# A change to a kernel

A Trainium2 kernel in Tile. Each change is traced through the code before it is run; then its result is given, and at the end why.

## The inputs

From the reference program:

~~~python
D_MODEL = 1024
BATCH = 1
SEQ = 1024
DEPTH = 2
N_MIXERS = 2
N_MLSTM_LAYERS = (DEPTH + 1) // 2
N_CONV_LAYERS = DEPTH // 2
MLSTM_INNER = 2 * D_MODEL
MLSTM_HEADS = 4
MLSTM_HEAD_DIM = MLSTM_INNER // MLSTM_HEADS
QKV_BLOCK = 4
MLSTM_CONV = 4
CHUNK = 64
CONF_KERNEL = 31
D_FF = 2816
FFN_CONV = 3
EPS = 1e-6
kernel_name = "hybrid_mlstm_conformer_convffn_adaln"
_first_inputs = setup_inputs
_narrow_inputs = setup_inputs
~~~

The reference program's inputs, by name, type and shape:

~~~text
x: float32 [1, 1024, 1024]
c: float32 [1, 1024]
ada_w: float32 [2, 1024, 6144]
ada_b: float32 [2, 6144]
norm_mix_g: float32 [2, 1024]
norm_ffn_g: float32 [2, 1024]
final_g: float32 [1024]
mlstm_w_up: float32 [1, 1024, 4096]
mlstm_conv_w: float32 [1, 4, 2048]
mlstm_conv_b: float32 [1, 2048]
mlstm_wq: float32 [1, 512, 4, 4]
mlstm_wk: float32 [1, 512, 4, 4]
mlstm_wv: float32 [1, 512, 4, 4]
mlstm_w_if: float32 [1, 6144, 8]
mlstm_b_if: float32 [1, 8]
mlstm_ln_w: float32 [1, 2048]
mlstm_skip: float32 [1, 2048]
mlstm_w_down: float32 [1, 2048, 1024]
conf_w_pw1: float32 [1, 1024, 2048]
conf_b_pw1: float32 [1, 2048]
conf_dw_w: float32 [1, 31, 1024]
conf_dw_b: float32 [1, 1024]
conf_ln_g: float32 [1, 1024]
conf_ln_b: float32 [1, 1024]
conf_w_pw2: float32 [1, 1024, 1024]
conf_b_pw2: float32 [1, 1024]
ffn_w_up: float32 [2, 1024, 5632]
ffn_conv_w: float32 [2, 3, 5632]
ffn_conv_b: float32 [2, 5632]
ffn_w_down: float32 [2, 2816, 1024]
~~~

## The kernel

This version passes the check below. Parts that the changes do not touch are left out, as marked.

~~~python
from contextlib import ExitStack
from itertools import chain
import concourse.bass as bass
import concourse.tile as tile
from concourse import mybir
from concourse._compat import with_exitstack
F32 = mybir.dt.float32
F32R = mybir.dt.float32r
AF = mybir.ActivationFunctionType
ALU = mybir.AluOpType
PSUM = bass.MemoryType.PSUM
DRAM = bass.MemoryType.DRAM
P = 128
D = 1024
S = 1024
DEPTH = 2
KB = D // P
HS = 512
NHALF = S // HS
INNER = 2048
IB = INNER // P
HEADS = 4
CB = IB // HEADS
DH = INNER // HEADS
NJ = S // P
FF = 2816
FB = FF // P
MK = 4
CK = 31
FK = 3
# ... lines 31 to 72 left out
def trunk(ctx, tc, a):
    nc = tc.nc
    v, sc, gp, pe = nc.vector, nc.scalar, nc.gpsimd, nc.tensor
    dma = nc.sync.dma_start
    main = ctx.enter_context(tc.tile_pool(name="main", bufs=1))
    hpool = ctx.enter_context(tc.tile_pool(name="hpool", bufs=16))
    wpool = ctx.enter_context(tc.tile_pool(name="wpool", bufs=3))
    tpool = ctx.enter_context(tc.tile_pool(name="tpool", bufs=4))
    psum = ctx.enter_context(tc.tile_pool(name="psum", bufs=8, space=PSUM))
    dpool = ctx.enter_context(tc.tile_pool(name="dpool", bufs=1, space=DRAM))
    def phase(name, bufs=1, side=None):
        return tc.tile_pool(name=name, bufs=bufs, side=side, reuse_waits="tile")
    uid = [0]
    def nm(s):
        uid[0] += 1
        return f"{s}_{uid[0]}"
    def ps(shape=(P, HS)):
        return psum.tile(list(shape), F32, tag="ps", name=nm("ps"), padded_shape=[P, HS])
    def t512(dt=F32, tag="t512"):
        return tpool.tile([P, HS], dt, tag=tag, name=nm(tag))
# ... lines 93 to 96 left out
    def pv(name, *idx):
        o, w = PAR[name]
        i = 0
        dims = {
            "ada_b": (DEPTH, 48),
            "gmix": (DEPTH, KB),
            "gffn": (DEPTH, KB),
            "mcw": (MK, IB),
            "fcw": (DEPTH, FK, 2 * FB),
            "fcb": (DEPTH, 2 * FB),
            "dww": (CK, KB),
        }.get(name, (w,))
        for n, k in zip(dims, idx):
            i = i * n + k
        left = 1
        for n in dims[len(idx):]:
            left *= n
            i *= n
        return par[:, o + i : o + i + left]
    def cv(name):
        o, w = CON[name]
        return con[:, o : o + w]
    ones = main.tile([P, P], F32, name="ones")
    gp.memset(ones, 1.0)
# ... lines 121 to 127 stand in the diff
    def raw_tile():
        return wpool.tile([P, 1024], F32, tag="raw", name=nm("raw"))
    def ada_block(layer, b):
        crep, pool, bufs = ada_
        w = pool.tile([P, D], F32, tag="ada", name=nm("ada"), bufs=bufs)
        dma(w, a["ada"][layer, b])
        v.scalar_tensor_tensor(w, w, 1.0, crep, ALU.mult, ALU.mult, accum_out=mod[:, layer, b : b + 1])
        v.tensor_tensor(mod[:, layer, b : b + 1], mod[:, layer, b : b + 1], pv("ada_b", layer, b), ALU.add)
    def scale_of(layer, which, k0, k1):
        g = pv("gmix" if which == 0 else "gffn", layer)
        b = 24 * which + 8
        v.scalar_tensor_tensor(
            sclA[:, layer, which, k0:k1], mod[:, layer, b + k0 : b + k1], 1.0, g[:, k0:k1], ALU.add, ALU.mult
        )
    def ada_part(layer, part):
        for k in range(KB):
            ada_block(layer, 8 * part + k)
        if part in (1, 4):
            scale_of(layer, part // 3, 0, KB)
# ... lines 147 to 165 stand in the diff
            )
    def proj(w, acts):
        o = ps()
        for k in range(len(acts)):
            proj_k(o, w, acts, k, len(acts))
        return o
    def inverse_rms(total):
        r = t512()
        sc.activation(r, total, AF.Sqrt, scale=1.0 / D, bias=epst)
# ... lines 175 to 186 left out
    def htile():
        return hpool.tile([P, 2, HS], F32R, tag="h", name=nm("h"))
    class Norm:
        def __init__(self, x, layer, which):
            self.x, self.layer, self.which = x, layer, which
            self.acts = [[], []]
            self.r = [None, None]
        def affine(self, k):
            layer, which = self.layer, self.which
            b = 24 * which + k
            return sclA[:, layer, which, k : k + 1], mod[:, layer, b : b + 1]
        def stats(self, h):
            if self.r[h] is None:
                self.r[h] = rms_scale(self.x, h * HS)
        def apply(self, h, k):
            if k < len(self.acts[h]):
                return
            A, sh = self.affine(k)
            t = t512()
            v.scalar_tensor_tensor(t, self.x[:, k, h * HS : (h + 1) * HS], A, self.r[h], ALU.mult, ALU.mult)
            hl = htile()
            sc.activation(hl[:, 0], t, AF.Identity, bias=sh)
            v.scalar_tensor_tensor(hl[:, 1], t, sh, hl[:, 0].bitcast(F32), ALU.add, ALU.subtract)
            self.acts[h].append(hl)
        def prepare(self, h):
# ... lines 212 to 217 stand in the diff
            if h:
                for k in range(0, KB, 2):
                    dma(self.x[:, k : k + 2, sl], a["x"][:, k : k + 2, sl])
            o = ps()
            for k in range(KB):
                s = t512()
                sc.activation(s, self.x[:, k, sl], AF.Square)
                if not h:
                    pe.matmul(o, ones, s, start=k == 0, stop=k == KB - 1)
                elif k:
                    gp.tensor_tensor(acc, acc, s, ALU.add)
                else:
                    acc = s
            if h:
                pe.matmul(o, ones, acc, start=True, stop=True)
            self.r[h] = inverse_rms(o)
        def apply(self, h, k):
            if h == 0:
                ada_block(0, 8 + k)
                ada_block(0, k)
                scale_of(0, 0, k, k + 1)
            A, sh = self.affine(k)
            xs = self.x[:, k, h * HS : (h + 1) * HS]
            (v, gp)[h].tensor_tensor(xs, xs, self.r[h], ALU.mult)
            hl = htile()
            sc.activation(hl[:, 0], xs, AF.Identity, scale=A, bias=sh)
            sc.activation(xs, xs, AF.Identity, scale=A, bias=sh)
            (v, gp)[h].tensor_tensor(hl[:, 1], xs, hl[:, 0].bitcast(F32), ALU.subtract)
            self.acts[h].append(hl)
    class Ready:
        def __init__(self, make):
            self.acts = [[], []]
            self.make = make
        def stats(self, h):
            pass
        def apply(self, h, k):
            self.acts[h].append(self.make(h, k))
    class Weights:
        def __init__(self, srcs):
            self.srcs = list(srcs)
            self.tiles = []
        def load(self, n, **kw):
            while len(self.tiles) < min(n, len(self.srcs)):
                self.tiles.append(load_weight(self.srcs[len(self.tiles)], **kw))
        def get(self, i):
            self.load(i + 2)
            return self.tiles[i]
    SKEW = 3
    def up_stream(ws, src, n, lead=3, both=False):
        ws.load(lead)
        first = [ws.tiles[i] for i in range(lead)]
        os = [[ps() for _ in range(lead)] for h in range(NHALF)]
        def lead_step(h, k, who=range(lead)):
            for i in who:
                if 0 <= k < KB:
                    proj_k(os[h][i], first[i], src.acts[h], k, KB)
        src.stats(0)
        if both:
            for k in range(KB + SKEW):
                for h, q in ((0, k), (1, k - SKEW)):
                    if 0 <= q < KB:
                        src.apply(h, q)
                        lead_step(h, q)
                if k == 0:
                    src.stats(1)
        else:
            for k in range(KB + SKEW):
                if k < KB:
                    src.apply(0, k)
                lead_step(0, k, range(lead - 1))
                lead_step(0, k - SKEW, range(lead - 1, lead))
                if k == 2:
                    src.stats(1)
            for k in range(KB):
                src.apply(1, k)
                lead_step(1, k)
        order = [(i, h) for h in range(NHALF) for i in range(lead)]
        if both:
            order.sort()
            order += [(lead, h) for h in range(NHALF)]
            for h in range(NHALF):
                os[h].append(proj(ws.get(lead), src.acts[h]))
        for i, h in order:
            yield i, h, os[h][i]
        for i in range(lead + both, n):
            w = ws.get(i)
            for h in range(NHALF):
                yield i, h, proj(w, src.acts[h])
    def conv_tile(pool, nk):
        u = pool.tile([P, nk - 1 + S], F32, tag="u", name=nm("u"), bufs=3)
        gp.memset(u[:, : nk - 1], 0.0)
        return u
    def causal_conv(pool, u, o, h, taps, bias, nk, bufs):
        c0 = h * HS
        sc.copy(u[:, nk - 1 + c0 : nk - 1 + c0 + HS], o)
        c = pool.tile([P, HS], F32, tag="c", name=nm("c"), bufs=bufs)
        sc.activation(c, o, AF.Identity, scale=taps[nk - 1], bias=bias)
        for i in range(nk - 2, -1, -1):
            v.scalar_tensor_tensor(c, u[:, i + c0 : i + c0 + HS], taps[i], c, ALU.mult, ALU.add)
        return c
# ... lines 318 to 379 stand in the diff
        hn_d = [dpool.tile([P, S], F32, name=f"hn_d{j}") for j in range(IB)]
        v_d = [dpool.tile([NJ, P, DH], F32, name=f"v_d{h}") for h in range(HEADS)]
        rows_d = dpool.tile([2, HEADS, S], F32, name="rows_d")
        if True:
            m4 = keep.tile([P, 2, IB, 4], F32, name="m4")
            biases = keep.tile([P, HEADS, NJ, NJ], F32, name="biases")
            vmean = keep.tile([P, HEADS, NJ], F32, name="vmean")
            mask4 = cv("mask4")
            g2 = k1.tile([P, IB, 9], F32, name="g2")
            g1r = k1.tile([P, 2, IB, 8], F32R, name="g1r")
            gst = [k1.tile([P, P], F32R, name=f"gst{i}") for i in range(2)]
            for g in gst:
                gp.memset(g.bitcast(F32), 0.0)
            grow = k1.tile([16, S], F32, name="grow")
# ... lines 394 to 400 stand in the diff
            with phase("m0", 1) as mp:
                wxt = mp.tile([P, IB * 4 * 4 + 3 * IB * 8 * 4], F32, name="wxt")
                dma(wxt, a["wx"])
                wkx = wxt[:, : IB * 16].rearrange("p (j i o) -> p j i o", j=IB, i=4)
                wif = [
                    wxt[:, IB * 16 + n * IB * 32 : IB * 16 + (n + 1) * IB * 32].rearrange(
                        "p (j g o) -> p j g o", j=IB, g=8
# ... lines 408 to 410 left out
                wq = pv("wq").rearrange("p (j o) -> p j o", j=IB)
# ... lines 412 to 418 left out
                g1 = mp.tile([P, IB, 8], F32, name="g1", bufs=1)
# ... lines 420 to 434 left out
            with ExitStack() as es:
                mp = es.enter_context(phase("m1", 2))
                def post(j, u, xc, xr):
# ... lines 438 to 440 left out
                    for h in range(NHALF):
                        sl = slice(h * HS, (h + 1) * HS)
# ... lines 443 to 458 left out
                    hd, jj = divmod(j, CB)
# ... lines 460 to 501 left out
                def gates():
# ... lines 503 to 522 left out
                    R = HEADS * NJ
# ... lines 524 to 575 left out
                    kt = gpool.tile([1, HEADS, NJ * NJ], F32, name="kt", bufs=1)
                    v.memset(kt, 0.0)
                    for d in range(1, NJ):
# ... lines 579 to 581 left out
                        src = kt[:, :, d - 1 : d - 1 + step * (n - 1) + 1 : step]
# ... lines 583 to 592 left out
                    at = gpool.tile([P, R], F32, name="gat", bufs=1)
# ... lines 594 to 617 left out
            with phase("m2", 2) as mp:
                spilled = (hn_d, xc_d, sz_d)
                early = {}
                def tail(n):
                    early[n, 0] = gated(n, 0, spilled, htile())
                    early[n, 1] = gated(n, 1, spilled, htile())
# ... lines 624 to 626 left out
                stream = up_stream(Weights(a["mdown"][m] for m in range(KB)), Ready(ready), KB, 2)
                stream = chain([next(stream)], stream)
                finish()
        return stream, spilled
    def attention(mp, xc_d, v_d, hn_d, rows_d, m4, biases, vmean, tail):
# ... lines 632 to 634 left out
        def load_keys(hd):
            xr, ms = [], []
            for cc in range(CB):
# ... lines 638 to 647 left out
                r = raw_tile()
                dma(r, xc_d[j])
                ts = [htile() for _ in range(NHALF)]
                for h, t in enumerate(ts):
                    split(r[:, h * HS : (h + 1) * HS], t[:, 0], t[:, 1])
                xr.append(ts)
            heads[hd] = [xr, ms, None]
        def load_values(hd):
            vr = []
            for I2 in range(NJ // 2):
                r = raw_tile()
# ... lines 659 to 673 stand in the diff
            c0 = hf * HS
            mr = mp.tile([P, HS], F32, tag="mr", name=nm("mr"))
            dma(mr, rows_d[0, hd : hd + 1, c0 : c0 + HS].broadcast_to([P, HS]))
            grep = mp.tile([P, HS], F32, tag="grep", name=nm("grep"))
            dma(grep, rows_d[1, hd : hd + 1, c0 : c0 + HS].broadcast_to([P, HS]))
            mdg = mp.tile([P, nJ, P], F32, tag="mdg", name=nm("mdg"))
            v.tensor_tensor(
# ... lines 681 to 683 left out
                ALU.add,
# ... lines 685 to 697 left out
        def scores(hd, hf, I):
# ... lines 699 to 714 left out
            for J in range(vlo // P, nJ):
                Jg = nJ * hf + J
                src = un["mdg"][:, J, :] if Jg == I else un["mr"][:, J * P : (J + 1) * P]
# ... lines 718 to 728 left out
            else:
                acc = un["acc"][:, vlo:]
                gp.tensor_tensor(acc, acc, w[:, vlo:], ALU.add)
            un["pt"][I] = pt
        def values(hd, hf, I):
            vr = heads[hd][2]
            un = units[hd, hf]
            _, tlo = span(hf, I)
            if I == 0:
                un["num"] = [ps() for _ in range(CB)]
            pt = un["pt"].pop(I)
            for cc in range(CB):
# ... lines 741 to 747 stand in the diff
                    )
        def evacuate(hd, hf):
            un = units[hd, hf]
            sq = un["sq"] = t512()
            un["nsb"] = []
            for cc in range(CB):
                t = mp.tile([P, HS], F32, tag="nsb", name=nm("nsb"), bufs=4)
                sc.copy(t, un["num"][cc])
                un["nsb"].append(t)
                s = sq if cc == 0 else t512()
                sc.activation(s, t, AF.Square)
# ... lines 759 to 778 left out
        LAG = 2
# ... lines 780 to 782 left out
        done = None
        for n in range(len(items) + LAG):
            if n < len(items):
                scores(*items[n])
            if n + 2 < len(items):
                hd, hf, I = items[n + 2]
# ... lines 789 to 796 left out
            if n >= LAG:
                hd, hf, I = items[n - LAG]
                values(hd, hf, I)
                if done:
                    finish(*done)
                    done = None
                if I == nJ * (hf + 1) - 1:
                    evacuate(hd, hf)
                    done = (hd, hf)
        return lambda: finish(*done)
    def gated(j, h, spilled, t):
        hn_d, xc_d, sz_d = spilled
        sl = slice(h * HS, (h + 1) * HS)
# ... lines 810 to 815 left out
        sc.activation(xc, xc, AF.Identity, scale=pv("skip", j))
# ... lines 817 to 820 left out
    def mlstm_down(stream, spilled, following):
        L = 0
        x = x_[0]
        gate = lambda m: mod[:, L, 16 + m : 17 + m]
        for k in range(KB):
            dma(x[:, k, :], a["x"][:, k, :])
        with phase("m3", 15) as mp:
            g = [[], []]
            def gate_next(h):
                t = mp.tile([P, 2, HS], F32R, tag="go", name=nm("go"))
                g[h].append(gated(KB + len(g[h]), h, spilled, t))
            for i, h, o in stream:
                residual(o, gate(i), i, h * HS)
                if h and i:
                    gate_next(0)
            gate_next(0)
            for h in range(NHALF):
                for m in range(KB):
                    o = proj(load_weight(a["mdown"][KB + m]), g[h])
                    if h and m == 1:
                        following()
# ... lines 842 to 848 stand in the diff
        ws = Weights([a["pw1"][b] for b in order + tail] + [a["pw2"][m] for h in range(NHALF) for m in range(KB)])
        stream = up_stream(ws, normed, len(order), 2)
        stream = chain([next(stream)], stream)
# ... lines 852 to 858 stand in the diff
        gb2 = yp.tile([P, KB], F32, name="gb2")
        mus = [yp.tile([P, HS], F32, name=f"cmu{h}") for h in range(NHALF)]
        sqs = [yp.tile([P, HS], F32, name="csq0"), None]
        v.tensor_tensor(gb2, mod[:, L, 16:24], pv("bpw2"), ALU.mult)
        def natural(j, h):
            y = ys[j][:, h * HS : (h + 1) * HS]
            if j in ON_PE:
# ... lines 866 to 921 left out
        with phase("conf", 2) as cp:
# ... lines 923 to 932 left out
            def conv_pe(j, U):
                w = raw_tile()[:, : 4 * 36].rearrange("p (g i) -> p g i", i=36)
                dma(w, a["w4"][:, 4 * ON_PE.index(j) : 4 * ON_PE.index(j) + 4])
                taps = cp.tile([P, 2, 4, 36], F32R, tag="w4r", name=nm("w4r"))
# ... lines 937 to 945 left out
            def conv_pe_group(j, u4, taps, g):
                G = 4 * j + g
# ... lines 948 to 985 left out
            def conv_pe_half(j, h):
# ... lines 987 to 989 left out
                for g in range(4):
                    G = 4 * j + g
# ... lines 992 to 1007 left out
                    for q in range(4):
                        sc.activation(
# ... lines 1010 to 1012 left out
                            bias=dwb4[32 * q : 32 * q + 32, G : G + 1],
                        )
                add_sum(j, h)
            def conv_dve(j, u, h, part):
                c0 = h * HS
                y = ys[j][:, c0 : c0 + HS]
                if part == 0:
                    sc.activation(
# ... lines 1021 to 1023 left out
                        scale=pv("dww", CK - 1, j),
                        bias=pv("dwb", j),
# ... lines 1026 to 1032 left out
            os, us, later, slow = {}, {}, [], []
            for i, h, o in stream:
# ... lines 1035 to 1041 left out
                if j in ON_PE:
# ... lines 1043 to 1047 left out
                    s4 = sg.rearrange("p (n r) -> p n r", r=4)
# ... lines 1049 to 1060 left out
                if h == NHALF - 1:
                    if j in ON_PE:
                        u4, taps = conv_pe(j, us[j])
# ... lines 1064 to 1086 left out
            def middle():
                for _ in square_sum(0):
                    pass
                conv_pe_half(p7, 0)
            glu_half(p6, 1, middle)
            first = mean_and_scale(0)
            next(first)
            glu_half(p7, 1, lambda: next(first))
            conv_pe_half(p6, 1)
            for k in range(KB // 2):
# ... lines 1097 to 1108 stand in the diff
        n0 = len(order) + len(tail)
        ws.load(n0 + lead)
        os = [ps() for _ in range(lead)]
        squares, rest = square_sum(1), mean_and_scale(1)
        next(squares)
        for k in range(KB):
            if k >= KB // 2:
                layer_norm(0, k)
            next(squares, None)
            for i in range(lead):
# ... lines 1119 to 1121 left out
        for h in range(NHALF):
            for m in range(KB):
                w = ws.get(n0 + h * KB + m)
                o = os[m] if not h and m < lead else proj(w, s8[h])
                if h and m == 1:
                    following()
                residual(o, mod[:, L, 16 + m : 17 + m], m, h * HS)
                if not h and m >= lead - 1:
                    next(rest, None)
                    if m > lead:
# ... lines 1132 to 1138 stand in the diff
    crep = mk1.tile([P, D], F32, name="crep")
    dma(crep, a["crep"])
    sc.activation(crep, crep, AF.Silu)
    es_x0 = ExitStack()
    xp = es_x0.enter_context(phase("x0"))
    x0 = xp.tile([P, KB, S], F32, name="x0")
    ada_[:] = crep, xp, 5
    for k in range(0, KB, 2):
        dma(x0[:, k : k + 2, :HS], a["x"][:, k : k + 2, :HS])
# ... lines 1148 to 1174 stand in the diff
    def col(t):
        t = t.reshape(-1, t.shape[-1])
        return t.reshape(t.shape[0], -1, P).transpose(2, 0, 1).reshape(P, -1)
    def blocks(w):
        k, m = w.shape
        return w.reshape(k // P, P, m // P, P).transpose(2, 1, 0, 3).reshape(m // P, P, k)
    def small(w):
        return w.reshape(IB, P, 4).transpose(1, 0, 2).reshape(P, IB * 4)
    parts = {
# ... lines 1184 to 1213 left out
    dw = np.zeros((CK + 9, D), np.float32)
    dw[5 : 5 + CK] = f["conf_dw_w"][0]
    w4 = np.stack([dw[r : r + 36] for r in range(4)]).reshape(4, 36, 32, 32)
    dwb4 = np.broadcast_to(f["conf_dw_b"][0].reshape(32, 32).T, (4, 32, 32)).reshape(P, 32)
    mask32 = (np.arange(P)[:, None] % 32 == np.arange(32)[None]).astype(np.float32)
    dwb4 = np.concatenate([dwb4, mask32], axis=1)
    wk = f["mlstm_wk"][0]
    wkx = np.broadcast_to(wk.reshape(IB, 32, 1, 16), (IB, 32, 4, 16)).reshape(IB, P, 16)
    wide = [wkx.transpose(1, 0, 2).reshape(P, -1)]
# ... lines 1223 to 1228 stand in the diff
        "par": par,
        "con": con,
        "wk": small(wk).reshape(P, IB, 4),
        "wx": np.concatenate(wide, axis=1),
        "w4": w4.transpose(0, 3, 2, 1).reshape(P, KB, 4, 36)[:, list(ON_PE)].reshape(P, -1, 36),
        "dwb4": dwb4,
        "ada": f["ada_w"].transpose(0, 2, 1).reshape(DEPTH, 48, P, D),
        "mup": blocks(f["mlstm_w_up"][0]),
        "mdown": np.concatenate([blocks(w) for w in f["mlstm_w_down"][0].reshape(2, 1024, D)]),
# ... lines 1238 to 1244 stand in the diff
    import numpy as np
    import concourse.bacc as bacc
    from concourse.bass_utils import run_bass_kernel_spmd
    arrays = layout(inputs)
    nc = bacc.Bacc("TRN2", target_bir_lowering=False, num_devices=1)
    aps = {
        k: nc.dram_tensor(f"in_{k}", t.shape, mybir.dt.from_np(t.dtype), kind="ExternalInput").ap()
        for k, t in arrays.items()
    }
    aps["out"] = nc.dram_tensor("out_y", (P, KB, S), F32, kind="ExternalOutput").ap()
# ... lines 1255 to 1259 left out
~~~

## The check

Each version is built for the chip and then run in the instruction-level simulator with its race detector on. The run must end, and the outputs must be finite and agree with the reference within bounds. A version can fail by a data race, a semaphore race, a deadlock, NaN or inf, wrong values, a read of memory that it has not written, or a refusal by the build. The simulator fills memory that was never written with NaN and refuses most reads of bytes that still belong to an earlier tile. Tile gives a tile its slot at its first write; tiles of one tag take their slots in the order in which the code first writes them, while other ready work may be reordered; a deadlock over slots is found when the kernel is built.

## Change 1, to the kernel above

~~~diff
--- before.py
+++ after.py
@@ -121,7 +121,13 @@
     epst = main.tile([P, 1], F32, name="epst")
     gp.memset(epst, EPS)
     ident = cv("ident")
-    x_ = []
+    x_, x_es = [None], [None]
+    def open_x(side):
+        x_es[0] = ExitStack()
+        pool = x_es[0].enter_context(phase(nm("xpool"), side=side))
+        x_[0] = pool.tile([P, KB, S], F32, name=nm("x"))
+    def close_x():
+        x_es[0].close()
     mod = main.tile([P, DEPTH, 48], F32, name="mod")
     sclA = main.tile([P, DEPTH, 2, KB], F32, name="sclA")
     ada_ = []
@@ -147,19 +153,25 @@
     def split(raw, out_hi, out_lo, engine=None):
         sc.copy(out_hi, raw)
         (engine or v).tensor_tensor(out_lo, raw, out_hi.bitcast(F32), ALU.subtract)
-    def load_weight(src, tag="wu", pool=wpool, bufs=3, ahead=30, engine=None):
+    def load_weight(src, tag="wu", pool=wpool, bufs=6, ahead=30, engine=None):
         with tc.high_priority(ahead):
             r = raw_tile()
-            dma(r, src)
-            w = pool.tile([P, 2, 1024], F32R, tag=tag, name=nm(tag), bufs=bufs)
-            split(r, w[:, 0], w[:, 1], engine)
-            return w
+            n = src.shape[-1] // 2
+            dma(r[:, : 2 * n], src)
+            w = []
+            for i in range(2):
+                t = pool.tile([P, 2, 512], F32R, tag=tag, name=nm(tag), bufs=bufs)
+                split(r[:, i * n : i * n + n], t[:, 0, :n], t[:, 1, :n], engine)
+                w.append(t)
+            return w, n // P
     PASS = ((0, 0), (0, 1), (1, 0))
     def proj_k(o, w, acts, k, nk):
+        tiles, n = w
+        t, c = tiles[k // n], k % n * P
         for n, (i, j) in enumerate(PASS):
             pe.matmul(
                 o,
-                w[:, i, k * P : (k + 1) * P],
+                t[:, i, c : c + P],
                 acts[k][:, j, :],
                 start=k == 0 and n == 0,
                 stop=k == nk - 1 and n == 2,
@@ -212,6 +224,26 @@
             self.stats(h)
             for k in range(KB):
                 self.apply(h, k)
+    class FfnNorm(Norm):
+        def __init__(self, layer):
+            super().__init__(x_[0], layer, 1)
+            self.spill = dpool.tile([P, KB, S], F32, name=nm("x_d"))
+        def plain(self, h, k):
+            A, sh = self.affine(k)
+            xs = self.x[:, k, h * HS : (h + 1) * HS]
+            v.scalar_tensor_tensor(xs, xs, A, self.r[h], ALU.mult, ALU.mult)
+            sc.activation(xs, xs, AF.Identity, bias=sh)
+            return xs
+        def stats(self, h):
+            for k in range(KB):
+                sl = slice(h * HS, (h + 1) * HS)
+                dma(self.spill[:, k, sl], self.x[:, k, sl])
+            super().stats(h)
+        def apply(self, h, k):
+            xs = self.plain(h, k)
+            hl = htile()
+            split(xs, hl[:, 0], hl[:, 1])
+            self.acts[h].append(hl)
     class FirstNorm(Norm):
         def stats(self, h):
             sl = slice(h * HS, (h + 1) * HS)
@@ -318,62 +350,303 @@
     def residual(o, gate, m, c0):
         xs = x_[0][:, m, c0 : c0 + HS]
         v.scalar_tensor_tensor(xs, o, gate, xs, ALU.mult, ALU.add)
-    def down_one(ws, ins, layer, m, c0):
-        o = ps()
-        n, last = 0, 3 * len(ws) - 1
-        for w, p in zip(ws, ins):
-            for i, j in PASS:
-                pe.matmul(o, w[:, i, m * P : (m + 1) * P], p[:, j, :], start=n == 0, stop=n == last)
-                n += 1
-        residual(o, mod[:, layer, 40 + m : 41 + m], m, c0)
-    def ffn(layer, normed, following):
-        with phase(nm("ffn"), 2) as fp:
-            u, c, p = {}, {}, {}
-            carry = fp.tile([P, 4, FK - 1], F32, name=nm("carry"), bufs=1)
-            def conv_half(b, h, o):
-                taps = [pv("fcw", layer, t, b) for t in range(FK)]
-                c[b, h] = causal_conv(fp, u[b], o, h, taps, pv("fcb", layer, b), FK, 4)
-                j = b % FB
-                if (j, h) in c and (FB + j, h) in c:
-                    g, val = c.pop((j, h)), c.pop((FB + j, h))
-                    sc.activation(g, g, AF.Silu)
-                    v.tensor_tensor(val, g, val, ALU.mult)
-                    p[j, h] = fp.tile([P, 2, HS], F32R, tag="p", name=nm("p"), bufs=6)
-                    split(val, p[j, h][:, 0], p[j, h][:, 1])
-            def downs(js):
-                return [load_weight(a["fdown"][layer, j], "wd", fp, 2) for j in js]
-            def flush(j):
-                ws = downs((j, j + 1))
+    def ring(*parts):
+        slots = [(pool, tag, n) for pool, tag, n in parts for _ in range(n)]
+        at = [0]
+        def take():
+            pool, tag, n = slots[at[0] % len(slots)]
+            at[0] += 1
+            return pool.tile([P, 2, HS], F32R, tag=tag, name=nm(tag), bufs=n)
+        return take
+    def chain_products(o, w, acts, n, first, last):
+        for k in range(n):
+            for q, (i, j) in enumerate(PASS):
+                pe.matmul(
+                    o,
+                    w[:, i, k * P : (k + 1) * P],
+                    acts[k][:, j, :],
+                    start=first and k == 0 and q == 0,
+                    stop=last and k == n - 1 and q == 2,
+                )
+    class Forms:
+        def __init__(self, g, val, take):
+            self.g, self.val, self.take = g, val, take
+            self.raw = [raw_tile(), None]
+            dma(self.raw[0], g)
+        def form(self, name, src):
+            t = self.take()
+            split(src, t[:, 0], t[:, 1])
+            setattr(self, name, t)
+        def early(self):
+            a11, a12 = self.raw[0][:, :HS], self.raw[0][:, HS:]
+            self.form("a11", a11)
+            self.form("a12", a12)
+        def late(self):
+            for _ in self.steps():
+                pass
+        def steps(self):
+            a11, a12 = self.raw[0][:, :HS], self.raw[0][:, HS:]
+            r = self.raw[1] = raw_tile()
+            dma(r, self.val)
+            a21, a22 = r[:, :HS], r[:, HS:]
+            s1 = t512()
+            gp.tensor_tensor(s1, a21, a22, ALU.add)
+            gp.tensor_tensor(a21, a11, a21, ALU.subtract)
+            gp.tensor_tensor(a11, s1, a11, ALU.subtract)
+            gp.tensor_tensor(a12, a12, a11, ALU.subtract)
+            for name, src in (("s1", s1), ("s3", a21), ("s2", a11), ("s4", a12), ("a22", a22)):
+                self.form(name, src)
+                yield
+    PRODUCTS = (("a11", "b11"), ("a12", "b21"), ("s1", "t1"), ("s3", "t3"), ("s2", "t2"), ("s4", "b22"), ("a22", "t4"))
+    class Seven:
+        def __init__(self, forms, right, n):
+            self.forms, self.right, self.n = forms, right, n
+            self.banks = [None] * 7
+        def product(self, q):
+            w, b = PRODUCTS[q]
+            o = self.banks[q] = ps()
+            chain_products(o, getattr(self.forms, w), self.right[b], self.n, True, True)
+    def right_forms(b11, b12, b21, b22, take, done=None):
+        def form(src):
+            t = take()
+            split(src, t[:, 0], t[:, 1])
+            return t
+        out = done or {"b11": form(b11), "b21": form(b21)}
+        gp.tensor_tensor(b11, b12, b11, ALU.subtract)
+        out["t1"] = form(b11)
+        out["b22"] = form(b22)
+        gp.tensor_tensor(b12, b22, b12, ALU.subtract)
+        out["t3"] = form(b12)
+        gp.tensor_tensor(b22, b22, b11, ALU.subtract)
+        out["t2"] = form(b22)
+        gp.tensor_tensor(b21, b21, b22, ALU.subtract)
+        out["t4"] = form(b21)
+        return out
+    HALF = KB // 2
+    CHUNK = 8
+    REST = FB - 2 * CHUNK
+    def ffn(layer, normed, following, side, other):
+        p_d = [dpool.tile([P, S], F32, name=nm("p_d")) for _ in range(FB)]
+        with ExitStack() as es_h:
+            hx = es_h.enter_context(phase(nm("hx"), side=side))
+            with ExitStack() as es_u:
+                ux = es_u.enter_context(phase(nm("ux"), side=side))
+                ffn_up(layer, normed, p_d, hx, ux, es_u, other)
+            open_x(other)
+            for k in range(KB):
+                dma(x_[0][:, k, :], normed.spill[:, k, :])
+            ffn_down(layer, p_d, hx, following, other)
+    def ffn_up(layer, normed, p_d, hx, ux, es_u, other):
+        first = ring((wpool, "wu", 6))
+        pairs = {}
+        def pair(j, take):
+            if j < FB:
+                pairs[j] = Forms(a["fup"][layer, j], a["fup"][layer, FB + j], take)
+                pairs[j].early()
+        LEAD = 2
+        for j in range(LEAD):
+            pair(j, first)
+        right = {"b11": normed.acts[0][:HALF], "b21": normed.acts[0][HALF:]}
+        seven = [Seven(pairs[j], right, HALF) for j in range(LEAD)]
+        u = {}
+        def channel(b, pool=ux):
+            u[b] = pool.tile([P, FK - 1 + S], F32, tag="u", name=nm("u"), bufs=2 + (pool is ux))
+            gp.memset(u[b][:, : FK - 1], 0.0)
+        def part(b, h):
+            return u[b][:, FK - 1 + h * HS : FK - 1 + (h + 1) * HS]
+        def join(j, s):
+            channel(j)
+            sc.copy(part(j, 1), s.banks[0])
+            v.tensor_tensor(part(j, 0), part(j, 1), s.banks[1], ALU.add)
+        for q in range(2):
+            for s in seven:
+                s.product(q)
+        for j, s in enumerate(seven):
+            join(j, s)
+        normed.stats(1)
+        pairs[0].late()
+        near = lambda: htile()
+        far = ring((hx, "hx", 12))
+        x = normed.x
+        at = lambda k, h: x[:, k, h * HS : (h + 1) * HS]
+        for name in ("t1", "t3", "b22", "t2", "t4"):
+            right[name] = []
+        def form(name, src, take):
+            t = take()
+            split(src, t[:, 0], t[:, 1])
+            right[name].append(t)
+        def sub(out, p, q):
+            gp.tensor_tensor(out, p, q, ALU.subtract)
+        for k in range(HALF):
+            normed.plain(1, k)
+            sub(at(k, 0), at(k, 1), at(k, 0))
+            form("t1", at(k, 0), near)
+        for k in range(HALF):
+            normed.plain(1, HALF + k)
+            sub(at(k, 1), at(HALF + k, 1), at(k, 1))
+            form("t3", at(k, 1), near)
+        for k in range(HALF):
+            form("b22", at(HALF + k, 1), far)
+            sub(at(HALF + k, 1), at(HALF + k, 1), at(k, 0))
+            form("t2", at(HALF + k, 1), far)
+        for k in range(HALF):
+            sub(at(HALF + k, 0), at(HALF + k, 0), at(HALF + k, 1))
+            form("t4", at(HALF + k, 0), far)
+        close_x()
+        rx = es_u.enter_context(phase(nm("rx"), side=other))
+        more = ring((wpool, "wu", 6), (rx, "wx", 3))
+        def conv(b, h):
+            taps = [pv("fcw", layer, t, b) for t in range(FK)]
+            c = rx.tile([P, HS], F32, tag="c", name=nm("c"), bufs=6)
+            sc.activation(c, part(b, h), AF.Identity, scale=taps[FK - 1], bias=pv("fcb", layer, b))
+            c0 = h * HS
+            for i in range(FK - 2, -1, -1):
+                v.scalar_tensor_tensor(c, u[b][:, i + c0 : i + c0 + HS], taps[i], c, ALU.mult, ALU.add)
+            return c
+        def tail(j, s, q):
+            if q in (0, 1, 3):
+                return
+            g, val = j, FB + j
+            o = s.banks
+            g0, g1 = part(g, 0), part(g, 1)
+            if q == 2:
+                s.gates = [conv(g, 0)]
+                channel(val, rx if j % 2 == 0 else ux)
+                sc.copy(part(val, 1), o[2])
+                return
+            v0, v1 = part(val, 0), part(val, 1)
+            if q == 4:
+                v.tensor_tensor(g1, g1, o[4], ALU.add)
+                v.tensor_tensor(v0, g1, o[3], ALU.add)
+                gp.tensor_tensor(g1, g1, v1, ALU.add)
+                gp.tensor_tensor(v1, v1, v0, ALU.add)
+            elif q == 5:
+                v.tensor_tensor(g1, g1, o[5], ALU.add)
+                s.gates.append(conv(g, 1))
+            elif q == 6:
+                v.tensor_tensor(v0, v0, o[6], ALU.add)
+                for h in range(NHALF):
+                    c = conv(val, h)
+                    sc.activation(s.gates[h], s.gates[h], AF.Silu)
+                    v.tensor_tensor(c, s.gates[h], c, ALU.mult)
+                    dma(p_d[j][:, h * HS : (h + 1) * HS], c)
+                del u[g], u[val]
+        steps = pairs[1].steps()
+        for q in range(2, 7):
+            next(steps)
+            for j, s in enumerate(seven):
+                s.product(q)
+                tail(j, s, q)
+        pair(LEAD, more)
+        pairs[LEAD].late()
+        for j in range(LEAD, FB):
+            s = Seven(pairs.pop(j), right, HALF)
+            for q in range(7):
+                s.product(q)
+                if q == 0:
+                    pair(j + 1, more)
+                if q == 1:
+                    join(j, s)
+                if q == 4 and j + 1 < FB:
+                    pairs[j + 1].late()
+                tail(j, s, q)
+    def ffn_down(layer, p_d, hx, following, other):
+        x = x_[0]
+        gate = lambda m: mod[:, layer, 40 + m : 41 + m]
+        with phase(nm("dx"), side=other) as dx:
+            take = ring((wpool, "wu", 6), (dx, "wx", 2))
+            far = ring((hx, "hx", 12))
+            for c in range(2):
+                forms = {}
+                def pair(m):
+                    if m < KB:
+                        forms[m] = Forms(a["fdownS"][layer, c, m], a["fdownS"][layer, c, m + 1], take)
+                        forms[m].early()
+                right = {name: [] for name in ("b11", "b21", "t1", "t3", "b22", "t2", "t4")}
+                s = None
+                for q in range(CHUNK // 2):
+                    r = []
+                    for i in range(2):
+                        r.append(raw_tile())
+                        dma(r[i], p_d[CHUNK * c + 2 * q + i])
+                    n = [0]
+                    def form():
+                        n[0] += 1
+                        return htile() if n[0] in (1, 2, 3, 5) else far()
+                    f = right_forms(r[0][:, :HS], r[0][:, HS:], r[1][:, :HS], r[1][:, HS:], form)
+                    for name in right:
+                        right[name].append(f[name])
+                    if q == 0:
+                        pair(0)
+                        forms[0].late()
+                        s = Seven(forms[0], right, CHUNK // 2)
+                        s.banks[:4] = [ps() for _ in range(4)]
+                    for z in range(4):
+                        w, b = PRODUCTS[z]
+                        t = getattr(s.forms, w)
+                        for y, (i, k) in enumerate(PASS):
+                            pe.matmul(
+                                s.banks[z],
+                                t[:, i, q * P : (q + 1) * P],
+                                right[b][q][:, k, :],
+                                start=q == 0 and y == 0,
+                                stop=q == CHUNK // 2 - 1 and y == 2,
+                            )
+                for m in range(0, KB, 2):
+                    if m:
+                        s = Seven(forms.pop(m), right, CHUNK // 2)
+                    kt = []
+                    for q in range(7):
+                        if m or q > 3:
+                            s.product(q)
+                        if q == 4:
+                            pair(m + 2)
+                        if q == 5 and m + 2 < KB:
+                            forms[m + 2].late()
+                        o = s.banks
+                        if q in (0, 2):
+                            kt.append(dx.tile([P, HS], F32, tag="kt", name=nm("kt"), bufs=2))
+                            sc.copy(kt[-1], o[q])
+                        if q in (0, 1):
+                            residual(o[q], gate(m), m, 0)
+                        elif q == 4:
+                            k1, k5 = kt
+                            v.tensor_tensor(k1, k1, o[4], ALU.add)
+                            residual(k1, gate(m), m, HS)
+                            residual(k5, gate(m), m, HS)
+                            v.tensor_tensor(k1, k1, o[3], ALU.add)
+                            residual(k1, gate(m + 1), m + 1, 0)
+                            gp.tensor_tensor(k5, k5, k1, ALU.add)
+                            residual(k5, gate(m + 1), m + 1, HS)
+                        elif q == 5:
+                            residual(o[5], gate(m), m, HS)
+                        elif q == 6:
+                            residual(o[6], gate(m + 1), m + 1, 0)
+            acts = [[], []]
+            def last(h):
+                j = FB - REST + len(acts[h])
+                r = raw_tile()[:, :HS]
+                dma(r, p_d[j][:, h * HS : (h + 1) * HS])
+                t = htile()
+                split(r, t[:, 0], t[:, 1])
+                acts[h].append(t)
+            ws = Weights([a["fdownP"][layer, m] for _ in range(NHALF) for m in range(KB)])
+            lead = 3
+            ws.load(lead)
+            os = [ps() for _ in range(lead)]
+            for k in range(REST):
+                last(0)
+                for i in range(lead):
+                    proj_k(os[i], ws.tiles[i], acts[0], k, REST)
+            for h in range(NHALF):
                 for m in range(KB):
-                    for h in range(NHALF):
-                        down_one(ws, [p[j, h], p[j + 1, h]], layer, m, h * HS)
-            order = [b for j in range(FB) for b in (j, FB + j)]
-            cut = 2 * (FB - 2)
-            ws = Weights([a["fup"][layer, b] for b in order + order[cut:]])
-            for i, h, o in up_stream(ws, normed, cut):
-                b = order[i]
-                if h == 0:
-                    u[b] = conv_tile(fp, FK)
-                conv_half(b, h, o)
-                if h == NHALF - 1 and b >= FB and b % 2 == FB % 2 and b > FB:
-                    flush(b - FB - 2)
-            tail = (FB - 4, FB - 2)
-            for h in range(NHALF):
-                for i, b in enumerate(order[cut:]):
-                    o = proj(ws.get(cut + h * 4 + i), normed.acts[h])
-                    if h and i == 0:
+                    w = ws.get(h * KB + m)
+                    o = os[m] if not h and m < lead else proj(w, acts[h])
+                    if h and m == 1:
                         following()
-                    u[b] = conv_tile(fp, FK)
-                    edge = u[b][:, HS : HS + FK - 1]
-                    if h:
-                        gp.tensor_copy(edge, carry[:, i])
-                    conv_half(b, h, o)
-                    if not h:
-                        gp.tensor_copy(carry[:, i], edge)
-                for j in tail:
-                    wd = downs((j, j + 1))
-                    for m in range(KB):
-                        down_one(wd, [p[j, h], p[j + 1, h]], layer, m, h * HS)
+                    residual(o, gate(m), m, h * HS)
+                    if not h and m >= 1 and len(acts[1]) < REST:
+                        last(1)
     def mlstm(normed, x0, keep, k1, es1, es_x0):
         xc_d = [dpool.tile([P, S], F32, name=f"xc_d{j}") for j in range(IB)]
         sz_d = [dpool.tile([P, S], F32, name=f"sz_d{j}") for j in range(IB)]
@@ -394,7 +667,7 @@
             gtok = k1.tile([P, NJ, 8], F32, name="gtok")
             lead = 3
             ws = Weights([a["mup"][j] for j in range(2 * IB)])
-            ws.load(1, tag="wux", pool=ada_[1], bufs=1, ahead=0, engine=gp)
+            ws.load(1, tag="wux", pool=ada_[1], bufs=2, ahead=0, engine=gp)
             ws.load(lead, ahead=0, engine=gp)
             stream = up_stream(ws, normed, 2 * IB, lead, True)
             stream = chain([next(stream)], stream)
@@ -659,15 +932,12 @@
                 r3 = r.rearrange("p (i c) -> p i c", i=2)
                 dma(r3, v_d[hd][2 * I2 : 2 * I2 + 2].rearrange("i s c -> s i c"))
                 pool, tag = ((wpool, "wu"), (mp, "vr"))[I2 % 2]
-                t = pool.tile([P, 2, 2, DH], F32R, tag=tag, name=nm("vr"), bufs=3)
                 for i in range(2):
-                    I = 2 * I2 + i
-                    b = vmean[:, hd, I : I + 1]
-                    sc.activation(t[:, 0, i], r3[:, i], AF.Identity, bias=b)
-                    v.scalar_tensor_tensor(
-                        t[:, 1, i], r3[:, i], b, t[:, 0, i].bitcast(F32), ALU.add, ALU.subtract
-                    )
-                vr.append(t)
+                    t = pool.tile([P, 2, DH], F32R, tag=tag, name=nm("vr"), bufs=6)
+                    b = vmean[:, hd, 2 * I2 + i : 2 * I2 + i + 1]
+                    sc.activation(t[:, 0], r3[:, i], AF.Identity, bias=b)
+                    v.scalar_tensor_tensor(t[:, 1], r3[:, i], b, t[:, 0].bitcast(F32), ALU.add, ALU.subtract)
+                    vr.append(t)
             heads[hd][2] = vr
         def queries(hd, hf):
             xr, ms, _ = heads[hd]
@@ -741,7 +1011,7 @@
                 for n, (i, j) in enumerate(PASS):
                     pe.matmul(
                         un["num"][cc][:, tlo:],
-                        vr[I // 2][:, i, I % 2, cc * P : (cc + 1) * P],
+                        vr[I][:, i, cc * P : (cc + 1) * P],
                         pt[:, j, tlo:],
                         start=I == 0 and n == 0,
                         stop=I == nJ * (hf + 1) - 1 and n == 2,
@@ -842,7 +1112,7 @@
                     residual(o, gate(m), m, h * HS)
                     if not h:
                         gate_next(1)
-    def conformer(normed, es_x, following):
+    def conformer(normed, following):
         L = 1
         order = [b for j in range(KB - len(PE_HALF)) for b in (j, KB + j)]
         tail = [b for h in range(NHALF) for j in PE_HALF for b in (j, KB + j)]
@@ -852,7 +1122,7 @@
         x_d = dpool.tile([P, KB, S], F32, name="x_d")
         for k in range(KB):
             dma(x_d[:, k, :], x_[0][:, k, :])
-        es_x.close()
+        close_x()
         es_y = ExitStack()
         yp = es_y.enter_context(phase("cy", side="right"))
         ys = [yp.tile([P, S], F32, name=f"cy{j}") for j in range(KB)]
@@ -1097,12 +1367,11 @@
                 layer_norm(0, k)
             conv_pe_half(p7, 1)
         def reload_x():
-            xpool = ctx.enter_context(phase("xpool2"))
+            open_x("left")
             zp = es_y.enter_context(phase("cz", side="right"))
             sqs[1] = zp.tile([P, HS], F32, name="csq1")
-            x_[0] = x = xpool.tile([P, KB, S], F32, name="x2")
             for k in range(KB):
-                dma(x[:, k, :], x_d[:, k, :])
+                dma(x_[0][:, k, :], x_d[:, k, :])
         reload_x()
         x = x_[0]
         lead = 3
@@ -1132,7 +1401,6 @@
                         for k in ((), (0, 1), (2, 3, 4), (5, 6, 7))[m - lead - 1]:
                             layer_norm(1, k)
         es_y.close()
-        return x
     es0, es1 = ExitStack(), ExitStack()
     mkeep = es0.enter_context(phase("mkeep"))
     mk1 = es1.enter_context(phase("mk1"))
@@ -1148,27 +1416,24 @@
     normed = FirstNorm(x0, 0, 0)
     stream, spilled = mlstm(normed, x0, mkeep, mk1, es1, es_x0)
     es0.close()
-    es_x = ExitStack()
-    xpool = es_x.enter_context(phase("xpool"))
-    x = xpool.tile([P, KB, S], F32, name="x")
-    x_.append(x)
-    n1 = Norm(x, 0, 1)
-    mlstm_down(stream, spilled, lambda: n1.prepare(0))
-    n2 = Norm(x, 1, 0)
-    ffn(0, n1, lambda: n2.prepare(0))
-    n3 = []
-    def begin_ffn():
-        n3.append(Norm(x_[0], 1, 1))
-        n3[0].prepare(0)
-    x = conformer(n2, es_x, begin_ffn)
+    open_x("right")
+    norms = [FfnNorm(0)]
+    mlstm_down(stream, spilled, lambda: norms[0].prepare(0))
+    def begin(make):
+        norms.append(make())
+        norms[-1].prepare(0)
+    ffn(0, norms[0], lambda: begin(lambda: Norm(x_[0], 1, 0)), "left", "right")
+    conformer(norms[1], lambda: begin(lambda: FfnNorm(1)))
     def final(c0):
+        x = x_[0]
         r = rms_scale(x, c0)
         for k in range(KB):
             xs = x[:, k, c0 : c0 + HS]
             v.scalar_tensor_tensor(xs, xs, pv("gfin")[:, k : k + 1], r, ALU.mult, ALU.mult)
             dma(a["out"][:, k, c0 : c0 + HS], xs)
-    ffn(1, n3[0], lambda: final(0))
+    ffn(1, norms[2], lambda: final(0), "right", "left")
     final(HS)
+    close_x()
 def layout(inp):
     import numpy as np
     f = {k: np.asarray(t) for k, t in inp.items()}
@@ -1223,6 +1488,7 @@
     wif = f["mlstm_w_if"][0].reshape(3, IB, 32, 4, 8).transpose(0, 1, 2, 4, 3)
     wif = np.broadcast_to(wif[:, :, :, None], (3, IB, 32, 4, 8, 4)).reshape(3, IB, P, 32)
     wide += [w.transpose(1, 0, 2).reshape(P, -1) for w in wif]
+    down = f["ffn_w_down"].reshape(DEPTH, FB, P, D)
     arrays = {
         "x": f["x"][0].T.reshape(KB, P, S).transpose(1, 0, 2),
         "crep": np.broadcast_to(f["c"], (P, D)),
@@ -1238,7 +1504,8 @@
         "pw1": blocks(f["conf_w_pw1"][0]),
         "pw2": blocks(f["conf_w_pw2"][0]),
         "fup": np.stack([blocks(w) for w in f["ffn_w_up"]]),
-        "fdown": f["ffn_w_down"].reshape(DEPTH, FB, P, D),
+        "fdownS": down[:, :16].reshape(DEPTH, 2, 4, 2, P, KB, P).transpose(0, 1, 5, 4, 3, 2, 6).reshape(DEPTH, 2, KB, P, D),
+        "fdownP": down[:, 16:].reshape(DEPTH, FB - 16, P, KB, P).transpose(0, 3, 2, 1, 4).reshape(DEPTH, KB, P, -1),
     }
     return {k: np.ascontiguousarray(t) for k, t in arrays.items()}
 def kernel(**inputs):
~~~

### Trace

1. Hunks in order.
- `open_x`/`close_x`: x (32 KiB) gets a pool on a chosen side.
- `load_weight`, `proj_k`: two `[P,2,512]` tiles per weight, tag `wu`, 6 slots.
- `FfnNorm`: spills x to DRAM, normalises in place.
- `ffn` rewritten as seven products: tags `raw`(3), `wu`(6), `h`(16), `hx`(12), `wx`, `u`, `c`(6), `kt`(2), `ps`(8), DRAM `p_d`.
- `wux` bufs 2; `vr` per I, bufs 6, with new indexing.
- Conformer and main sequence use `open_x`/`close_x`.
- Layout: `fdownS`, `fdownP`.

2. `proj_k`. Width 1024: n=512, `n // P`=4, k=5 reads `tiles[1]`, column 128. Width 768: n=384, 3 blocks, k=5 reads `tiles[1]` columns 256:384, inside the written `:n`. `t, c` are fixed before the loop rebinds `n`. Three weights still fill `wu`. `load_values` holds 4 of 6 `wu` and 4 of 6 `vr`, and `vr[I]` follows append order. Other users of a weight may stand in left-out lines.

3. Pool nesting. Layer 0: x right; `hx`, `ux` left; `close_x()`; `rx` right; `es_u` closes `rx`, `ux`; x right, `dx` above it; `dx`, `hx` close. Conformer: x closes, `cy` right, x left, `cz` right, `es_y.close()`. Layer 1 mirrors the sides. Each side closes last-opened first.

4. Is the spill taken from finished, unnormalised x? `prepare(0)` fires at `h and m == 1`, after all half-0 residuals. `dma(self.spill...)` precedes `plain`, a write-after-read that Tile orders. `normed.stats(1)` runs once in `ffn_up`, before `plain(1, k)`. Both halves are written before `dma(x_[0][:, k, :], normed.spill[:, k, :])`.

5. Algebra, up. `s1`=A21+A22, `s3`=A11−A21, `s2`=s1−A11, `s4`=A12−s2, each in-place write after the `early` split. Right side: `at(k,0)`=B12−B11=t1; `at(k,1)`=B22−B12=t3; `b22` is formed before it becomes B22−t1=t2; t4=B21−t2. With banks o0..o6: g0=o0+o1=C11. At q=4, g1=o0+o4, v0=g1+o3, g1+=o2 (held in v1), v1=o2+v0. Then g1+=o5, v0+=o6.
Test with scalars A=(1,2;3,4), B=(5,6;7,8): s1=7, s3=−2, s2=6, s4=−4, t1=1, t3=2, t2=7, t4=0. o=5,14,7,−4,42,−32,0. C11=19, C12=47+7−32=22, C21=43, C22=50: the true product.

6. Algebra, down. `right_forms` builds the same forms, with b11/b12 from `p_d[8c+2q]` and b21/b22 from `p_d[8c+2q+1]`. `fdownS` axes after the transpose are (layer, c, m, row, i, q, column): columns `:HS` are i=0, block q, matching j=8c+2q. Residuals: x[m,0]+=o0+o1; x[m,HS]+=k1+k5+o5; x[m+1,0]+=(k1+o3)+o6; x[m+1,HS]+=k5+k1+o3. These equal step 5's sums. `fdownP[m]` holds j=16..21 in order, and `last` counts j from `FB - REST`=16; `last(1)` runs at m=1..6, six tiles before h=1.

7. Can `raw` and `wu` lock in the lead? `pair(0)`, `pair(1)` take raw 1, 2 and wu 1–4. Products 0, 1 of both pairs free those four. `pairs[0].late()` takes raw 3 and five wu: two unused, three freed. Raw 1 and 3 release when those splits finish, so `pairs[1].steps()` gets its raw. Its s1 takes the sixth slot; each later form needs the slot product q−1 freed, issued before `next(steps)`. No cycle.

8. Steady rings. `more` has 9 positions. j=2 holds 0–6; `pair(3)` at q=0 takes 7, 8 (`wx`); `late` at q=4 takes 9–13, reusing 0–4, whose products are already issued. j=3: positions 14, 15 reuse 5, 6 of pair 2. At j=21 `pair(22)` does nothing. In `ffn_down` the ring has 8: new form i reuses the previous pair's form i−1; `late` at q=5 needs at most form 5. `ws.load(3)` later needs six wu, all freed by the c=1 products.

9. `h` and `hx`. Up: 8 (`acts[0]`) + t1, t3 (8) = 16; `hx` b22, t2, t4 = 12. Down: calls 1, 2, 3, 5 give 16 `h`, the other three 12 `hx`, per chunk. Chunk 1's forms wait only on chunk 0's products, issued earlier. Tail: `acts[0]` 6 + `acts[1]` 6; `following` adds 8 after `acts[0]` is released, 14. Both tags are full at the peak and never over.

10. `u`, `c`, `kt`, PSUM. Lead: u[0], u[1], u[23] fill `ux`'s 3; u[22] goes to `rx`. `c`: four gates, then two value convolutions, 6. `rx` waits for x's release, which needs the splits into `h` and `hx`, but no matmul of the seven products. PSUM: four banks until `join`, then o3 held to q=4, at most two per pair; down holds four open groups in separate banks, each with `start` on its first matmul. `kt` releases both tiles at q=4.

11. Written before read. `channel` zeroes the 2-column edge. `conv(g,0)` reads columns 0:514, edge plus g0. `conv(g,1)` follows q=5, `conv(val,h)` follows q=6. Every `p_d[j]` half is written at q=6, and read through the same tile.

12. Operand legality. The Trainium skill, "PSUM — Partial Sum Buffer", says GpSimd cannot reach PSUM and a VectorE instruction takes one PSUM input at most. Every `gp.tensor_tensor` here names raw, x, `u`, `t512` or `kt`. `v.tensor_tensor(v0, g1, o[3])` and `join` read one bank each. Consecutive gp instructions use the same partitions.

13. Space per partition beyond the fixed pools, `u` at 4104 bytes. Old ffn: x 32768 + u 12312 + c 8192 + p 24576 + wd 16384 + carry 32 = 94264. New lead: 32768 + 49152 + 12312 = 94232. New steady: hx 49152 + ux 12312 + wx 12288 + c 12288 + u 8208 = 94248. Down: 49152 + 32768 + 8192 + 4096 = 94208. All lie below the old sum. If `u` is padded to 4128, steady is 94368 against 94336, 32 bytes more. The sizes of `par` and `con` are left out, so the distance to the limit cannot be formed.

14. Precision. Sums are formed in fp32 before the hi/lo split, and the three passes remain. Cancellation between products enlarges rounding by a small factor; the bounds are not printed.

15. Weighing. No traced fault is certain. Possible ones, in order met: a space refusal on a margin of tens of bytes, a slot cycle where `h`, `hx` and `c` run exactly full, then rounding beyond the bounds. The riskiest new access is the in-place normalisation of x and the reload from `spill`; `dma(self.spill[:, k, sl], self.x[:, k, sl])` in `stats`, ahead of every `plain`, closes it. The forecast is a pass.

Verdict before the run: it passes the check (chance of passing: 66 in 100).

### Result

The version passed the check.

## Why change 1 passed

A near version deadlocked:

~~~text
DeadlockException: Deadlock detected!
Tile u_1383_8588 (needed by I-8589, InstMemset from kernel.py::454) is waiting for a slot of tag 'u' of pool 'rx_1291' (bufs=2); all of that tag's slots are held by u_1297_8004, u_1337_8276.
Tile c_1314_8149 (needed by I-8150, InstActivation from kernel.py::501) is waiting for a slot of tag 'c' of pool 'rx_1291' (bufs=4); all of that tag's slots are held by c_1296_8000, c_1299_8020, c_1309_8110, c_1311_8128.
Tile u_1360_8432 (needed by I-8433, InstMemset from kernel.py::454) is waiting for a slot of tag 'u' of pool 'ux_1241' (bufs=3); all of that tag's slots are held by u_1300_8024, u_1334_8255, u_1357_8411.
[cut]
~~~

From that version to this one:

~~~diff
--- before.py
+++ after.py
@@ -498,5 +498,5 @@
         def conv(b, h):
             taps = [pv("fcw", layer, t, b) for t in range(FK)]
-            c = rx.tile([P, HS], F32, tag="c", name=nm("c"), bufs=4)
+            c = rx.tile([P, HS], F32, tag="c", name=nm("c"), bufs=6)
             sc.activation(c, part(b, h), AF.Identity, scale=taps[FK - 1], bias=pv("fcb", layer, b))
             c0 = h * HS
~~~

The place where the near version locked is tag `c`, allocated in `conv` by `c = rx.tile([P, HS], F32, tag="c", name=nm("c"), bufs=6)` in this version. The lead loop runs two pairs side by side. `s.gates = [conv(g, 0)]` at q=2 takes one tile per pair, and `s.gates.append(conv(g, 1))` at q=5 takes another, so four gates are live. A gate's last read is `v.tensor_tensor(c, s.gates[h], c, ALU.mult)` at q=6, which also needs the fifth tile from `c = conv(val, h)`.

The deciding rule comes from the code and the check: a tile gets its slot at its first write, so a tag needs more slots than the tiles whose release depends on the new tile.

With `bufs=4` the message shows `c_1314_8149`, an `InstActivation`, waiting while four `c` tiles hold every slot. Counting `nm` calls from `rx_1291`, `c_1296` and `c_1299` are the q=2 gates, `c_1309` and `c_1311` are the q=5 gates, and `c_1314` is pair 0's first `conv(val, h)`. None of the four gates can be released before the waiting tile is written. The `u` waits likely follow from it, since `u[val]` is last read by the blocked convolution. Tile found the cycle while building, so no program existed.

With six slots the fifth tile is written, and its multiply frees a gate. By the same count five slots would break the cycle (not run). The replaced `causal_conv` call passed with 4 because each pair was multiplied as soon as `(j, h)` and `(FB + j, h)` both existed.

On a chip. No chip run of this version is shown, and a pass in the simulator leaves that open.

The trace in hindsight. Step 10 decided it with "four gates, then two value convolutions"; the near version's message bears out the four held tiles. Its total of 6 overstates the need, since only one value convolution must be live beside the four gates.

Step 15 is false in "`h`, `hx` and `c` run exactly full". For `c`, five tiles must be live together against six slots, because the first multiply frees a gate (five not run). For `h` (16) and `hx` (12) the counts hold.

Step 15 named the spill as the riskiest access; the evidence points to `c`.

The pass settles, for the build and the simulator, the doubts on space, slot cycles and rounding. Step 2 left other weight users to left-out lines, step 13 lacked the sizes of `par` and `con`, and step 14 lacked the bounds.

To carry over. When a change interleaves two pipelines that hold tiles of one tag until a later tile of that same tag is written, count the held tiles across both pipelines at that write and check that `bufs` exceeds the count.
